# A change to a kernel

A Trainium2 kernel in raw Bass. Each change is traced through the code before it is run; then its result is given, and at the end why.

## The inputs

From the reference program:

~~~python
D_MODEL = 1024
BATCH = 1
SEQ = 1024
DEPTH = 1
DEC_BATCH = 8
DEC_SEQ = 4
PAST_LEN = 8192
PAGE_SIZE = 128
HEAD_DIM = 64
N_HEADS = 8
D_ATTN = N_HEADS * HEAD_DIM
D_CONV = D_MODEL - D_ATTN
CONV_WIDTH = 3
WINDOWS = (128, 512, 2048)
DILATIONS = (1, 4, 16)
MAX_WINDOW = max(WINDOWS)
Q_BLOCK = 128
D_IN = 3 * D_ATTN + 3 * D_CONV
D_FF = -(-8 * D_MODEL // (3 * 256)) * 256
RMS_EPS = 1e-6
ATTN_SCALE = HEAD_DIM ** -0.5
NEG_INF = -1e30
kernel_name = "hymba_longnet_shortconv_step"
_drawn_inputs = setup_inputs
def setup_inputs(seed: int = 0) -> dict:
    key = jax.random.key(seed)
    ks = jax.random.split(key, 16)
    f32 = jnp.float32
    n_buf = min(MAX_WINDOW, PAST_LEN)
    def nrm(k, shape, scale):
        return jax.random.normal(k, shape, f32) * scale
    return {
        'x_prompt': nrm(ks[0], (BATCH, SEQ, D_MODEL), 1.0),
        'x_sample': nrm(ks[1], (DEC_BATCH, DEC_SEQ, D_MODEL), 1.0),
        'state_attn_k': nrm(ks[2], (DEPTH, DEC_BATCH, n_buf, N_HEADS, HEAD_DIM), 1.0),
        'state_attn_v': nrm(ks[3], (DEPTH, DEC_BATCH, n_buf, N_HEADS, HEAD_DIM), 1.0),
        'state_conv': nrm(ks[4], (DEPTH, DEC_BATCH, CONV_WIDTH - 1, D_CONV), 1.0),
        'norm_mix_g': 1.0 + nrm(ks[5], (DEPTH, D_MODEL), 0.01),
        'w_in': nrm(ks[6], (DEPTH, D_MODEL, D_IN), D_MODEL ** -0.5),
        'w_conv': nrm(ks[7], (DEPTH, CONV_WIDTH, D_CONV), CONV_WIDTH ** -0.5),
        'w_out': nrm(ks[8], (DEPTH, D_ATTN + D_CONV, D_MODEL), (D_ATTN + D_CONV) ** -0.5),
        'norm_ffn_g': 1.0 + nrm(ks[9], (DEPTH, D_MODEL), 0.01),
        'w_gate': nrm(ks[10], (DEPTH, D_MODEL, D_FF), D_MODEL ** -0.5),
        'w_up': nrm(ks[11], (DEPTH, D_MODEL, D_FF), D_MODEL ** -0.5),
        'w_down': nrm(ks[12], (DEPTH, D_FF, D_MODEL), D_FF ** -0.5),
        'norm_final_g': 1.0 + nrm(ks[13], (D_MODEL,), 0.01),
    }
def setup_inputs(seed=0):
    import zlib
    import numpy as np
    out = dict(_drawn_inputs(seed))
    spreads = {}
    factors = {'norm_mix_g': 3.827,
     'norm_ffn_g': 39.864,
     'norm_final_g': 30.028,
     'state_attn_k': 2.942,
     'state_attn_v': 3.572}
    for name, (base, spread) in spreads.items():
        noise = np.random.default_rng([zlib.crc32(name.encode()), seed]).standard_normal(out[name].shape)
        drawn = base * np.exp(spread * noise) if base else spread * noise
        out[name] = __import__('jax').numpy.asarray(drawn.astype(out[name].dtype))
    for name, factor in factors.items():
        out[name] = (out[name] * factor).astype(out[name].dtype)
    return out
~~~

## The kernel

This version passes the check below. Parts that the changes do not touch are left out, as marked.

~~~python
from contextlib import ExitStack
import numpy as np
import concourse.bass as bass
from concourse import mybir
F32 = mybir.dt.float32
F32R = mybir.dt.float32r
I32 = mybir.dt.int32
I16 = mybir.dt.int16
ALU = mybir.AluOpType
ACT = mybir.ActivationFunctionType
AX = mybir.AxisListType
P = 128
D = 1024
KT = D // P
PROMPT = 1024
NB, NT = 8, 4
SAMP = NB * NT
# ... lines 18 to 33 left out
KEYS = 4 * FAR // 16 + PAST - FAR
# ... lines 35 to 50 left out
def f32(ap):
    return ap.bitcast(F32)
def build(nc, xT, w, gains, taps, conv_state, state_k, state_v, yT, kT, v_out, conv_tail):
    with ExitStack() as ctx:
        def sb(name, shape, dt=F32):
            return ctx.enter_context(nc.sbuf_tensor(name, shape, dt))
        def sem(name):
            return ctx.enter_context(nc.semaphore(name))
# ... lines 59 to 71 left out
        with nc.sbuf_tensor("early", [P, 2, 4, TOK], F32) as early:
            pass
        with nc.sbuf_tensor("combo_b", [P, 2, 2, 4 * HT], F32R) as combo_b:
# ... lines 75 to 80 left out
        with ExitStack() as ffn:
# ... lines 82 to 84 left out
            with nc.sbuf_tensor("norms", [P, 3, 4, HT], F32) as norms:
# ... lines 86 to 118 left out
        A22, S4 = (tuple(combo_b[:, q, x, :].rearrange("p (k t) -> p k t", k=4) for x in range(2)) for q in range(2))
        A21 = S1
        S3 = tuple(combo_c[:, x, :].rearrange("p (k t) -> p k t", k=4) for x in range(2))
        MOVING = {"P1": A11, "P2": A12, "P3": S4, "P4": A22, "P5": S1, "P6": S2, "P7": S3}
        y11, y12, y21 = (norms[:, i, :, :] for i in range(3))
        s3_f, y22 = (early[:, 1, 2 * x:2 * x + 2, :].rearrange("p k t -> p (k t)").rearrange("p (k t) -> p k t", k=4)
# ... lines 125 to 146 left out
        u_s = u_c[:, 2 + PROMPT:].rearrange("p (b t) -> p b t", b=NB)
        count8 = work[:, 3220:4244]
        bias_h = [[work[:, 0:1024], work[:, TOK:TOK + 1024]],
                  [out32[:, :, :].rearrange("p a t -> p (a t)")[:, 0:1024], work[:, 2 * TOK:2 * TOK + 1024]]]
        key_age, key_a, key_b = (work[:, 960 * i:960 * i + 960] for i in range(3))
        key_t, key_n = (work[:, 2880 + 480 * i:3360 + 480 * i].bitcast(I16) for i in range(2))
        k_ring = [resid[:, 4 * ROW * i:4 * ROW * (i + 1)].rearrange("p (j n) -> p j n", j=4) for i in range(2)]
        key_bias = resid[:, 8 * ROW:8 * ROW + KEYS + 2 * SAMP]
        v_ring = [v_buf[:, i, :].rearrange("p (j n) -> p j n", j=4) for i in range(2)]
        s_row = out32[:, :, :].rearrange("p a t -> p (a t)")[:, 0:ROW]
        o_b = resid[:, 0:512]
        stack = [resid[:, 5376:8448], late[:, 1, 4:8, :].rearrange("p k t -> p (k t)")[:, 0:3072]]
        st_q = [s[:, 0:1024] for s in stack]
        st_k = [s[:, 1024:2048] for s in stack]
        st_v = [s[:, 2048:3072].rearrange("p (k e) -> p k e", k=KT) for s in stack]
        late_p = late[:, 0, 4:8, :].rearrange("p k t -> p (k t)")
        p_turn = [[v_buf[:, b, :].rearrange("p (k t) -> p k t", k=KT) for b in range(2)],
                  [late_p[:, 2048 * b:2048 * b + 2048].rearrange("p (k t) -> p k t", k=KT) for b in range(2)]]
        recip = [[q_blk[:, t, 4 * h:4 * h + 4, :].rearrange("p b x -> p (b x)") for h in range(2)] for t in range(4)]
        o_mixed = [s_turn[:, 4 + 2 * b:6 + 2 * b, :].rearrange("p a t -> p (a t)") for b in range(2)]
        def prow(t, h):
            i = t % KT
            n = P * (i + 1)
            if i == 0:
                return out32[:, :, :].rearrange("p a t -> p (a t)")[:, 1024 + P * h:1024 + P * h + P]
            if i == 1:
                return s_turn[:, 2 * h:2 * h + 2, :].rearrange("p a t -> p (a t)")
            base, room = ((3840, 768), (0, 896), (1792, 1024))[(i - 2) % 3]
            return resid[:, base + room * h:base + room * h + n]
        ps = ctx.enter_context(nc.psum_tensor("ps", [P, 8, 512], F32))
        q_d = nc.dram_tensor("q_d", [4, P, TOK], F32).ap()
        consts_in, part_in = sem("consts_in"), sem("part_in")
        x_in = [sem(f"x_in{k}") for k in range(KT)]
        w_in = [sem(f"w_in{i}") for i in range(STAGE)]
        rows_stored = [sem(f"rows_stored{i}") for i in range(OUT_RING)]
        k_ld, v_ld = [sem("k_ld0"), sem("k_ld1")], [sem("v_ld0"), sem("v_ld1")]
        qk_in, v_in = [sem("qk_in0"), sem("qk_in1")], [sem("v_in0"), sem("v_in1")]
        x2_in = [sem(f"x2_in{k}") for k in range(KT)]
# ... lines 185 to 191 stand in the diff
        cols_summed, col_mean, col_root, col_rec = (sem(n) for n in ("cols_summed", "col_mean", "col_root", "col_rec"))
        spread, last_ss = sem("spread"), sem("last_ss")
        conv_lo, q_zeroed = sem("conv_lo"), sem("q_zeroed")
        ss_done = sem("ss_done")
        half_cols, half_spread = sem("half_cols"), sem("half_spread")
        job_done, gate_done, down_done = sem("job_done"), sem("gate_done"), sem("down_done")
        s_scored, s_turned, s_pv, s_chan = sem("s_scored"), sem("s_turned"), sem("s_pv"), sem("s_chan")
        scored, turned, pv_done = sem("scored"), sem("turned"), sem("pv_done")
        sq_done, root, hi_done = sem("sq_done"), sem("root"), sem("hi_done")
        row_copied, val_copied, h_copied, conv_hi = sem("row_copied"), sem("val_copied"), sem("h_copied"), sem("conv_hi")
        s_exped, s_copied = sem("s_exped"), sem("s_copied")
        exped, act_copied, mix_hi, v_kept = sem("exped"), sem("act_copied"), sem("mix_hi"), sem("v_kept")
        h_sq = sem("h_sq")
        half_hi, half_root = sem("half_hi"), sem("half_root")
        p1_kept, u2_kept, p7_kept, silu1, silu2, hid_hi1, hid_hi2 = (
            sem(n) for n in ("p1_kept", "u2_kept", "p7_kept", "silu1", "silu2", "hid_hi1", "hid_hi2"))
        dve_chain = sem("dve_chain")
        half_mean, half_rec, half_diag = sem("half_mean"), sem("half_rec"), sem("half_diag")
        mean_sq, y_done, last_done = sem("mean_sq"), sem("y_done"), sem("last_done")
        kept, own_put = sem("kept"), sem("own_put")
        c_used, b_used, tail_done = sem("c_used"), sem("b_used"), sem("tail_done")
        s_biased, s_weighed, s_kept, s_mixed = sem("s_biased"), sem("s_weighed"), sem("s_kept"), sem("s_mixed")
        biased, rec_done = sem("biased"), sem("rec_done")
        dve_copied, mixed, mix_lo = sem("dve_copied"), sem("mixed"), sem("mix_lo")
        h_done, h_ss = sem("h_done"), sem("h_ss")
        last_cols, last_mean, last_root, last_rec, last_diag, last_spread = (
            sem(n) for n in ("last_cols", "last_mean", "last_root", "last_rec", "last_diag", "last_spread"))
        t_made, gate1, gate2, up2, hidden1, hidden2, hid_lo1, hid_lo2, added, dve_lo = (
            sem(n) for n in ("t_made", "gate1", "gate2", "up2", "hidden1", "hidden2", "hid_lo1", "hid_lo2", "added", "dve_lo"))
        block = ctx.enter_context(nc.Block())
        def cols(c):
            return slice(CH * c, CH * (c + 1))
        def half(h):
            return slice(HT * h, HT * (h + 1))
        def quarter(c):
            return slice(QC * c, QC * (c + 1))
        def two_banks(b):
# ... lines 229 to 236 left out
        def half_unit(f, product):
# ... lines 238 to 240 left out
            return {"P1": g[:, 0:512], "P2": g[:, 512:1024], "P6": t2, "P7": u[:, 0:512], "P5": t1,
                    "P4": g[:, 512:1024], "P3": u[:, 512:1024]}[product]
# ... lines 243 to 261 left out
        def _(sp):
# ... lines 263 to 368 left out
            for i, (what, f) in enumerate(LOADS):
                if i < STAGE:
                    sp.wait_ge(w_split, 2 * (FFN0 - STAGE + i) + 2)
                elif i >= RAWS:
                    sp.wait_ge(half_split, raw_used(i - RAWS))
# ... lines 374 to 380 left out
        def _(pool):
# ... lines 382 to 386 left out
            def split(u, slot, stage, arrived, released, hi=None, lo=None):
# ... lines 388 to 394 left out
                pool.tensor_tensor(lo, w_stage[:, stage, :], f32(hi), ALU.subtract).then_inc(w_split, 1)
# ... lines 396 to 412 left out
            pool.tensor_tensor(w_lo[:, 0, 0:256], w_stage[:, 0, 0:256], f32(w_hi[:, 0, 0:256]), ALU.subtract
# ... lines 414 to 417 left out
            pool.tensor_tensor(w_lo[:, 0, 256:1024], w_stage[:, 0, 256:1024], f32(w_hi[:, 0, 256:1024]), ALU.subtract
# ... lines 419 to 429 left out
            def conv_low(p):
                pool.wait_ge(conv_hi, p + 1)
                pool.tensor_tensor(pair_lo[:, p, :], acc_c, f32(pair_hi[:, p, :]), ALU.subtract).then_inc(conv_lo, 1)
# ... lines 433 to 435 left out
                    conv_low((u - CONV0 - 5) // 3)
            def spread_reciprocals(t):
                pool.wait_ge(rec_done, t + 1)
                if t == 0:
                    pool.wait_ge(s_scored, 8)
                if t >= 4:
                    pool.wait_ge(turned, rec_fill((t - 4) // 2) + 1)
                for h in range(2):
                    x = 2 * (t % 4) + h
                    pool.tensor_scalar(recip[t % 4][h], ident[:, :], row_rec[:, x:x + 1], None, ALU.mult).then_inc(spread, 1)
            def mixed_low(u):
                g, q = u // 4, 256 * (u % 4)
                pool.wait_ge(mix_hi, u + 1)
                pool.tensor_tensor(act_lo[:, g, q:q + 256], o_mixed[u % 2], f32(act_hi[:, g, q:q + 256]),
                                   ALU.subtract).then_inc(mix_lo, 1)
            spread_reciprocals(0)
            spread_reciprocals(1)
            for t in range(2, STEPS):
                spread_reciprocals(t)
                if t == 4:
                    conv_low(3)
                if t % 2 == 0 and t >= 6:
                    mixed_low((t - 6) // 2)
                if t == KT:
                    straight(OUT0 + 1)
                if t == 2 * KT:
                    straight(OUT0 + 2)
            for u in range(STEPS // 2 - 3, STEPS // 2):
                mixed_low(u)
            def weight_low(f, product):
                pool.wait_ge(half_hi, SPLIT_NO[f, product])
                cols_ = half_slots(f, product)
                pool.tensor_tensor(w_lo_row[:, cols_], half_unit(f, product), f32(w_hi_row[:, cols_]), ALU.subtract
                                   ).then_inc(half_split, 1)
            def down_low(p, e):
                f = 2 * p + e
                pool.wait_ge(half_hi, SPLIT_NO["down", f])
# ... lines 473 to 478 stand in the diff
                raw_ready(pool, "up", f)
                if f > 1:
                    pool.wait_ge(half_split, max(SPLIT_NO[f - 1, "P5"], SPLIT_NO[f - 1, "P6"]))
                    pool.wait_ge(t_made, 4 * (f - 1))
                pool.tensor_tensor(t1, u[:, 0:512], g[:, 0:512], ALU.subtract).then_inc(t_made, 1)
                pool.wait_ge(t_made, 4 * f - 3)
                pool.tensor_tensor(t2, u[:, 512:1024], t1, ALU.subtract).then_inc(t_made, 1)
                pool.tensor_tensor(u[:, 0:512], u[:, 512:1024], u[:, 0:512], ALU.subtract).then_inc(t_made, 1)
            def last_weight_sum(f):
                g = raw("gate", f)
                pool.wait_ge(half_split, SPLIT_NO[f, "P2"])
                pool.wait_ge(t_made, 4 * f - 1)
                pool.tensor_tensor(g[:, 512:1024], g[:, 512:1024], t2, ALU.subtract).then_inc(t_made, 1)
            def second_hidden(f):
                pool.wait_ge(silu2, f + 1)
                pool.wait_ge(up2, f)
                pool.tensor_tensor(b2, b2, b3, ALU.mult).then_inc(hidden2, 1)
            def hidden_low1(f):
                pool.wait_ge(hid_hi1, f + 1)
                hi, lo = (hidden_tile(x, f)[:, half(0)].rearrange("p (x t) -> p x t", x=2) for x in range(2))
                pool.tensor_tensor(lo, b1[f % 2], f32(hi), ALU.subtract).then_inc(hid_lo1, 1)
            def hidden_low2(f):
                pool.wait_ge(hid_hi2, f + 1)
                hi, lo = (hidden_tile(x, f)[:, half(1)].rearrange("p (x t) -> p x t", x=2) for x in range(2))
                pool.tensor_tensor(lo, b2, f32(hi), ALU.subtract).then_inc(hid_lo2, 1)
            pool.wait_ge(pv_done, STEPS // 2)
            for u in range(OUT0 + 3, FFN0):
                straight(u)
            weight_low(0, "G")
            weight_low(0, "U")
# ... lines 509 to 514 stand in the diff
            weight_low(1, "P4")
            weight_low(1, "P6")
            weight_low(2, "P2")
            weight_low(1, "P5")
            weight_sums(2)
            weight_low(2, "P7")
            hidden_low2(0)
            weight_low(2, "P6")
            hidden_low1(0)
            last_weight_sum(2)
            weight_low(1, "P3")
            second_hidden(1)
            weight_low(2, "P5")
            hidden_low2(1)
            weight_low(2, "P4")
            weight_low(2, "P3")
            hidden_low1(1)
            for f in range(2, FT):
                p = f // 2 - 1
                if f > 2:
                    weight_low(f, "P3")
                if f == FT - 1:
                    down_low(PAIRS - 2, 0)
                    down_low(PAIRS - 2, 1)
                    second_hidden(f)
                    hidden_low2(f)
                    hidden_low1(f)
                    down_low(PAIRS - 1, 0)
                    down_low(PAIRS - 1, 1)
                elif f % 2 == 0 and f < FT - 2:
                    down_low(p, 0)
                    down_low(p, 1)
                    weight_sums(f + 1)
                    weight_low(f + 1, "P1")
                    second_hidden(f)
                    hidden_low2(f)
                    weight_low(f + 1, "P2")
                    last_weight_sum(f + 1)
                    hidden_low1(f)
                    for product in ("P6", "P7", "P5", "P4"):
                        weight_low(f + 1, product)
                else:
# ... lines 557 to 560 left out
                    for product in ("P6", "P7", "P5"):
# ... lines 562 to 574 left out
        def _(pe):
            def unit_ready(u):
                pe.wait_ge(w_split, 2 * u + 2)
            def three_pass(out, unit_slot, k, wcols, rhs_hi, rhs_lo, first, last):
                hi, lo = w_hi[:, unit_slot, wcols], w_lo[:, unit_slot, wcols]
                pe.matmul(out, hi, rhs_hi, start=first, stop=False)
# ... lines 581 to 634 left out
            def sample_turn(b):
                first, own = SAMP * (1 - b), KEYS * b
                pe.wait_ge(s_exped, b + 1)
                for i in range(KBLK):
                    mm = pe.transpose(ps[:, i // 4, P * (i % 4):P * (i % 4) + P],
                                      s_row[:, first + P * i:first + P * i + P], ident[:, :])
# ... lines 641 to 865 left out
                    mm = pe.matmul(ps[:, bank, o:o + P], ones[:, :], diag[:, (3 * c + x) % 8, :], start=True, stop=True)
                mm.then_inc(last_spread, 1)
            def half_columns(h):
                pe.wait_ge(h_ss, HALF_END[h])
                for x in range(2):
                    for i, o in enumerate(HALF_TILES):
                        at = HT * h + QC * x + o
                        mm = pe.matmul(ps[:, 4, 3 * x + i:3 * x + i + 1], ssum_o[:, at:at + P], ones[:, 0:1],
                                       start=True, stop=True)
                mm.then_inc(half_cols, 1)
            def half_rows(h):
                pe.wait_ge(half_diag, 6 * h + 6)
                for x in range(2):
                    for i, o in enumerate(HALF_TILES):
                        mm = pe.matmul(ps[:, RSTD_BANK[h] + x, o:o + P], ones[:, :], diag_h[:, 3 * x + i, :],
                                       start=True, stop=True)
                mm.then_inc(half_spread, 1)
            for j in range(2, OUT_JOBS):
                out_job(j)
                if j == COLUMNS_BEHIND:
                    half_columns(0)
                if j == ROWS_BEHIND:
                    half_rows(0)
            def plain_job(product):
                bank = {"G1": 6, "U1": 2, "G2": 0, "U2": 2}[product]
                pe.wait_ge(half_split, SPLIT_NO[0, product[0]])
                if product == "G1":
                    pe.wait_ge(y_done, KT)
                elif product == "U1":
                    pe.wait_ge(h_done, OUT_JOBS)
                elif product == "G2":
                    pe.wait_ge(y_done, 2 * KT)
                else:
                    pe.wait_ge(hidden1, 1)
                first, second = (A11, A12) if product[1] == "1" else (A21, A22)
                at = half_slots(0, product[0])
                hi, lo = w_hi_row[:, at], w_lo_row[:, at]
                for x in range(2):
# ... lines 904 to 910 stand in the diff
                            half_rows(1)
                        x_hi, x_lo = first if k < 4 else second
                        wk = slice(P * k, P * k + P)
                        pe.matmul(out, hi[:, wk], x_hi[:, k % 4, tk], start=(k == 0), stop=False)
                        pe.matmul(out, hi[:, wk], x_lo[:, k % 4, tk], start=False, stop=False)
                        mm = pe.matmul(out, lo[:, wk], x_hi[:, k % 4, tk], start=False, stop=(k == KT - 1))
                mm.then_inc(gate_done, 1)
            def gate_job(f, product):
                bank = {"P2": 4, "P4": 0, "P7": 0}.get(product, 6 if f % 2 else 2)
                pe.wait_ge(half_split, SPLIT_NO[f, product])
                if product == "P1":
                    if f == 1:
                        pe.wait_ge(silu1, 1)
                    elif f == 2:
                        pe.wait_ge(hidden2, 1)
                    elif f % 2 == 0 or f == FT - 1:
                        pe.wait_ge(hidden1, f - 1)
                elif product == "P2":
                    if f == 1:
                        pe.wait_ge(half_mean, 2)
                        pe.wait_ge(h_ss, OUT_JOBS)
                    else:
                        pe.wait_ge(gate1, f - 1)
                elif product == "P7":
                    if f == 1:
                        pe.wait_ge(silu2, 1)
                    else:
                        pe.wait_ge(gate2, f - 1)
                elif product == "P6":
                    pe.wait_ge(p1_kept, f)
                elif product == "P5":
                    pe.wait_ge(u2_kept, f)
                elif product == "P3":
                    pe.wait_ge(up2, f)
                elif product == "P4":
                    pe.wait_ge(p7_kept, f)
                at = half_slots(f, product)
                hi, lo = w_hi_row[:, at], w_lo_row[:, at]
                x_hi, x_lo = MOVING[product]
                first = product in ("P1", "P2", "P7")
                for x in range(2):
# ... lines 952 to 954 left out
                    for k in range(4):
                        if f == 1 and x == 0 and product in FIRST_LOWS:
                            pe.wait_ge(dve_lo, FIRST_LOWS[product] + k + 1)
                        wk = slice(P * k, P * k + P)
                        pe.matmul(out, hi[:, wk], x_hi[:, k, tk], start=(k == 0 and first), stop=False, skip_group_check=not first)
                        pe.matmul(out, hi[:, wk], x_lo[:, k, tk], start=False, stop=False, skip_group_check=not first)
                        mm = pe.matmul(out, lo[:, wk], x_hi[:, k, tk], start=False, stop=(k == 3), skip_group_check=not first)
                mm.then_inc(gate_done, 1)
            def down(p):
                last, bank = p == PAIRS - 1, 2 if p == PAIRS - 2 else 6
                pe.wait_ge(half_split, SPLIT_NO["down", 2 * p + 1])
# ... lines 966 to 1009 left out
        def _(act):
# ... lines 1011 to 1015 left out
            def combo_high(which, y, k, made):
                act.wait_ge(y_done, made)
                copy(which[0][:, k, :], y[:, k, :]).then_inc(hi_done, 1)
# ... lines 1019 to 1107 left out
            def square(which, j):
                n, c = H_ORDERS[which][j]
                act.wait_ge(h_done, OUT_JOBS * which + j + 1)
                if which == 0 and j >= 1:
                    act.wait_ge(h_ss, j)
                if which == 0 and j == 0:
                    act.wait_ge(act_copied, copied_through(STEPS, 0))
                    act.wait_ge(dve_copied, copied_through(STEPS - 1, 1))
                if which == 1 and j >= 6:
                    act.wait_ge(last_ss, j - 5)
                if which == 0:
                    act.activation(ps[:, 5, 0:QC], res[:, n, quarter(c)], ACT.Square).then_inc(h_sq, 1)
                else:
                    act.activation(sq6[j % 6], res[:, n, cols(c)], ACT.Square).then_inc(h_sq, 1)
            def bank_of(f):
                return 6 if f % 2 else 2
            def keep_p1(f):
                act.wait_ge(gate_done, GATE_NO[f, "P1"])
                if f >= 2:
                    act.wait_ge(hid_lo1, f - 1)
                copy(b1[f % 2], two_banks(bank_of(f))).then_inc(p1_kept, 1)
            def keep_u2(f):
                act.wait_ge(gate_done, GATE_NO[f, "P6"])
                act.wait_ge(hid_lo2, f)
                copy(b2, two_banks(bank_of(f))).then_inc(u2_kept, 1)
            def keep_p7(f):
                act.wait_ge(gate_done, GATE_NO[f, "P7"])
                if f > 1:
                    act.wait_ge(hidden2, f)
                copy(b3, two_banks(0)).then_inc(p7_kept, 1)
            def silu_first(f):
                if f:
                    act.wait_ge(gate1, f)
                    act.activation(b1[f % 2], b1[f % 2], ACT.Silu).then_inc(silu1, 1)
                else:
                    act.wait_ge(gate_done, GATE_NO[0, "G1"])
                    act.wait_ge(half_spread, 2)
                    act.activation(b1[0], two_banks(6), ACT.Silu).then_inc(silu1, 1)
            def silu_second(f):
                if f:
                    act.wait_ge(gate2, f)
                    act.activation(b2, b2, ACT.Silu).then_inc(silu2, 1)
                else:
                    act.wait_ge(gate_done, GATE_NO[0, "G2"])
                    act.activation(b2, two_banks(0), ACT.Silu).then_inc(silu2, 1)
            def hidden_free(f):
                if f == FT - 1:
                    act.wait_ge(gate_done, GATE_NO[f, "P1"])
# ... lines 1156 to 1165 stand in the diff
                copy(hidden_tile(0, f)[:, half(0)].rearrange("p (x t) -> p x t", x=2), b1[f % 2]).then_inc(hid_hi1, 1)
            def hidden_high2(f):
                act.wait_ge(hidden2, f + 1)
                hidden_free(f)
                copy(hidden_tile(0, f)[:, half(1)].rearrange("p (x t) -> p x t", x=2), b2).then_inc(hid_hi2, 1)
            def weight_high(f, product):
                free_slots(act, POS[f, product], 1 if f else 2)
                if product in ("G", "P1", "P2"):
                    raw_ready(act, "gate", f)
                elif product in ("U", "P3"):
                    raw_ready(act, "up", f)
                else:
                    act.wait_ge(t_made, 4 * (f - 1) + ("P5", "P6", "P7", "P4").index(product) + 1)
                copy(w_hi_row[:, half_slots(f, product)], half_unit(f, product)).then_inc(half_hi, 1)
            def down_high(p, e):
                f, pos = 2 * p + e, DOWN_POS[p] + 2 * e
                if f == FT - 1:
                    act.wait_ge(gate_done, GATE_NO[f, "P2"])
                else:
                    free_slots(act, pos, 2)
                raw_ready(act, "down", f)
                copy(last_hi if f == FT - 1 else w_hi_row[:, slots(pos, 2)], raw("down", f)).then_inc(half_hi, 1)
            def half_sqrt(h):
                act.wait_ge(half_mean, h + 1)
                act.activation(r_half[:, h, :], r_half[:, h, :], ACT.Sqrt).then_inc(half_root, 1)
            def half_diagonals(h):
                act.wait_ge(half_rec, h + 1)
                if h:
                    act.wait_ge(half_spread, h)
                for i in range(3):
                    act.activation(diag_h[:, i, :], ident[:, :], ACT.Copy, scale=r_half[:, h, i:i + 1]).then_inc(half_diag, 1)
            for j in range(COLUMNS_BEHIND + 1):
                square(0, j)
            half_sqrt(0)
            half_diagonals(0)
            for j in range(COLUMNS_BEHIND + 1, ROWS_BEHIND + 1):
                square(0, j)
            for k in range(4):
                combo_high(A11, y11, k, Y11_AT[k])
            square(0, ROWS_BEHIND + 1)
            for k in range(4):
                combo_high(A12, y12, k, Y12_AT[k])
            for j in range(ROWS_BEHIND + 2, OUT_JOBS - 2):
                square(0, j)
                if j == OUT_JOBS - 4:
                    weight_high(0, "G")
            square(0, OUT_JOBS - 2)
            weight_high(0, "U")
            square(0, OUT_JOBS - 1)
            half_sqrt(1)
            half_diagonals(1)
            weight_high(1, "P1")
            weight_high(1, "P2")
            silu_first(0)
            for k in range(4):
                combo_high(A21, y21, k, Y21_AT[k])
            for k in range(4):
                combo_high(A22, y22, k, Y22_AT[k])
            weight_high(1, "P7")
            keep_p1(1)
            weight_high(2, "P1")
            for k in range(4):
                combo_high(S3, s3_f, k, S3_AT[k])
            silu_second(0)
            weight_high(1, "P4")
            weight_high(1, "P6")
            for k in range(4):
                combo_high(S2, y11, k, S2_AT[k])
            weight_high(2, "P2")
            weight_high(1, "P5")
            act.wait_ge(gate_done, GATE_NO[0, "U2"])
            for k in range(2):
                combo_high(S1, y21, k, S1_AT[k])
            keep_p7(1)
# ... lines 1240 to 1246 stand in the diff
            hidden_high2(0)
            hidden_high1(0)
            keep_u2(1)
            weight_high(2, "P6")
            keep_p1(2)
            silu_second(1)
            weight_high(1, "P3")
            weight_high(2, "P5")
            hidden_high2(1)
            weight_high(2, "P4")
            weight_high(2, "P3")
            hidden_high1(1)
            for f in range(2, FT):
                p, odd = f // 2 - 1, f % 2 == 1 and f < FT - 1 or f == FT - 2
                if f > 2:
                    keep_p1(f)
                    weight_high(f, "P3")
                silu_first(f)
                if odd:
                    weight_high(f + 1, "P1")
                keep_u2(f)
                if odd:
                    weight_high(f + 1, "P2")
                else:
                    down_high(PAIRS - 2 if f == FT - 1 else p, 0)
                keep_p7(f)
                if odd:
                    weight_high(f + 1, "P6")
                    weight_high(f + 1, "P7")
                else:
                    down_high(PAIRS - 2 if f == FT - 1 else p, 1)
                silu_second(f)
                if odd:
                    weight_high(f + 1, "P5")
                elif f < FT - 1:
                    weight_high(f + 1, "P1")
                hidden_high2(f)
# ... lines 1284 to 1289 left out
                elif not odd:
                    for product in ("P2", "P6", "P7", "P5", "P4"):
# ... lines 1292 to 1310 left out
        def _(dve):
# ... lines 1312 to 1336 left out
            def key_steps():
# ... lines 1338 to 1344 left out
                yield chain(dve.tensor_scalar(own, own, 1.0, None, ALU.subtract))
# ... lines 1346 to 1374 left out
            def combo_low(first, y, which, k):
                dve.wait_ge(hi_done, first + k + 1)
                dve.tensor_tensor(which[1][:, k, :], y[:, k, :], f32(which[0][:, k, :]), ALU.subtract).then_inc(dve_lo, 1)
            def raw_low(k):
                dve.wait_ge(raw_hi, k + 1)
                dve.scalar_tensor_tensor(act_lo[:, k, :], res[:, k, :], g_sb[:, 0, k:k + 1], f32(act_hi[:, k, :]),
                                         ALU.mult, ALU.subtract).then_inc(raw_lo, 1)
# ... lines 1382 to 1397 left out
            dve.tensor_tensor(w_lo[:, 1, :], w_stage[:, 1, :], f32(w_hi[:, 1, :]), ALU.subtract).then_inc(w_split, 1)
# ... lines 1399 to 1527 left out
            def biased_scores(t, h):
                i, x = t % KT, 2 * (t % 4) + h
                n = P * (i + 1)
                first = 512 * min(score_halves(t))
                dve.tensor_tensor_reduce(
                    prow(t, h), ps[:, 2 * h:2 * h + 2, :].rearrange("p a b -> p (a b)")[:, first:first + n],
# ... lines 1534 to 1550 left out
            def sample_mixed():
# ... lines 1552 to 1555 left out
                dve.tensor_tensor(act_lo[:, 0:4, PROMPT:TOK], o_s[:, :, :], f32(act_hi[:, 0:4, PROMPT:TOK]),
                                  ALU.subtract).then_inc(s_mixed, 1)
# ... lines 1558 to 1615 left out
            def add_product(which, j):
                n, c = H_ORDERS[which][j]
                if which == 0:
# ... lines 1619 to 1639 left out
            def second_up(f):
                dve.wait_ge(gate_done, GATE_NO[f, "P5"])
# ... lines 1642 to 1647 left out
            def first_hidden(f):
                dve.wait_ge(gate_done, GATE_NO[f, "P3" if f else "U1"])
                dve.wait_ge(silu1, f + 1)
                dve.tensor_tensor(b1[f % 2], two_banks(6 if f % 2 else 2), b1[f % 2], ALU.mult).then_inc(hidden1, 1)
            def plain_hidden():
                dve.wait_ge(gate_done, GATE_NO[0, "U2"])
                dve.wait_ge(silu2, 1)
                dve.tensor_tensor(b2, two_banks(2), b2, ALU.mult).then_inc(hidden2, 1)
            def add_down(p, i):
                n, c = divmod(i, NC)
                bank = 2 if p == PAIRS - 2 else 6
                dve.wait_ge(down_done, 24 * p + i + 1)
                dve.tensor_tensor(res[:, n, cols(c)], ps[:, bank + i % 2, 0:CH], res[:, n, cols(c)],
                                  ALU.add).then_inc(added, 1)
            for j in range(COLUMNS_BEHIND + 1):
                add_product(0, j)
                add_squares(j)
            half_means(0)
            half_reciprocals(0)
            for j in range(COLUMNS_BEHIND + 1, ROWS_BEHIND + 1):
                add_product(0, j)
                add_squares(j)
            for y, a, first in ((y11, A11, 0), (y12, A12, 4)):
                normal(y, 0, first, 0)
                normal(y, 1, first + 1, 0)
                combo_low(first, y, a, 0)
                normal(y, 2, first + 2, 0)
                combo_low(first, y, a, 1)
                normal(y, 3, first + 3, 0)
                combo_low(first, y, a, 2)
                combo_low(first, y, a, 3)
                if first == 0:
                    add_product(0, ROWS_BEHIND + 1)
                    add_squares(ROWS_BEHIND + 1)
            for j in range(ROWS_BEHIND + 2, OUT_JOBS):
                add_product(0, j)
                add_squares(j)
            half_means(1)
# ... lines 1686 to 1705 stand in the diff
            combo_low(16, s3_f, S3, 0)
            combined(s3_f, y11, y21, 2, ALU.subtract, Y21_AT[2])
            combo_low(16, s3_f, S3, 1)
            combined(s3_f, y11, y21, 3, ALU.subtract, Y21_AT[3])
# ... lines 1710 to 1720 stand in the diff
            plain_hidden()
            for k in range(4):
                combo_low(20, y11, S2, k)
            for k in range(4):
                combo_low(24, y21, S1, k)
            for k in range(4):
                combined(y12, y12, y11, k, ALU.subtract, S2_AT[k])
            for k in range(4):
                combo_low(28, y12, S4, k)
            second_gate(1)
            second_up(1)
            first_hidden(1)
            for f in range(2, FT):
                first_gate(f)
                second_up(f)
                second_gate(f)
                first_hidden(f)
                if f % 2 == 0 and f < FT - 2:
                    for i in range(NC * KT):
                        add_down(f // 2 - 1, i)
            for i in range(NC * KT):
                add_down(PAIRS - 2, i)
            def last_means(c):
                dve.wait_ge(last_cols, c + 1)
                sums = ps[:, c, 0:3] if c < NC - 1 else ps[:, 2:5, 0]
                dve.tensor_scalar(r_last[:, 3 * c:3 * c + 3], sums, 1.0 / D, EPS, ALU.mult, ALU.add
                                  ).then_inc(last_mean, 1)
            def last_reciprocals(c):
                dve.wait_ge(last_root, c + 1)
                dve.reciprocal(r_last[:, 3 * c:3 * c + 3], r_last[:, 3 * c:3 * c + 3]).then_inc(last_rec, 1)
                if c == NC - 1:
                    dve.wait_ge(last_rec, c + 1)
                    dve.tensor_scalar(diag[:, (3 * c + 2) % 8, :], ident[:, :], r_last[:, 3 * c + 2:3 * c + 3], None,
                                      ALU.mult).then_inc(last_diag, 1)
            def last_normals(c, ks):
                dve.wait_ge(last_spread, c + 1)
                for k in ks:
                    dve.scalar_tensor_tensor(res[:, k, cols(c)], res[:, k, cols(c)], g_sb[:, 2, k:k + 1],
# ... lines 1759 to 1778 left out
        self.eng, self.sem, self.base, self.n = eng, sem, 0, 0
# ... lines 1780 to 1808 left out
PRODUCTS = ["P1", "P2", "P6", "P7", "P5", "P4", "P3"]
FIRST_GATES = [(0, "G1"), (0, "U1"), (1, "P1"), (1, "P2"), (0, "G2"), (0, "U2"), (1, "P7"), (2, "P1"), (1, "P4"), (1, "P6"),
               (2, "P2"), (1, "P5"), (2, "P7"), (2, "P6"), (1, "P3"), (2, "P5"), (2, "P4"), (2, "P3")]
FIRST_POS = {(0, "G"): 0, (0, "U"): 2, (1, "P1"): 4, (1, "P2"): 5, (1, "P7"): 10, (2, "P1"): 11, (1, "P4"): 6, (1, "P6"): 7,
             (2, "P2"): 8, (1, "P5"): 9, (2, "P7"): 12, (2, "P6"): 13, (1, "P3"): 14, (2, "P5"): 15, (2, "P4"): 16, (2, "P3"): 17}
# ... lines 1814 to 1826 left out
LOAD = {what: i for i, what in enumerate(LOADS)}
POS, DOWN_POS, GATE_NO, SPLIT_NO, GATE_AT, DOWN_AT = {}, {}, {}, {}, {}, {}
def lay_out():
    pos, splits = 0, 0
    for i, what in enumerate([w for w in ORDER if w[0] != "down"]):
        GATE_NO[what] = i + 1
    for what in ORDER:
        if what[0] == "down":
            pos += what[1] == PAIRS - 1
            DOWN_POS[what[1]] = pos
            assert pos % SLOTS in (0, 1, 2, 4)
            for x in range(4):
                DOWN_AT[pos + x] = 24 * what[1] + 12 * (x % 2) + 12
            for e in range(2):
                SPLIT_NO["down", 2 * what[1] + e] = splits = splits + 1
            pos += 4
        elif what[0] == 0:
            if what[1][1] == "1":
                POS[0, what[1][0]] = at = FIRST_POS[0, what[1][0]]
                SPLIT_NO[0, what[1][0]] = splits = splits + 1
                GATE_AT[at] = GATE_AT[at + 1] = GATE_NO[0, what[1][0] + "2"]
                pos += 2
        else:
            POS[what] = FIRST_POS.get(what, pos)
            GATE_AT[POS[what]] = GATE_NO[what]
            SPLIT_NO[what] = splits = splits + 1
            pos += 1
lay_out()
def raw_used(i):
    what, f = LOADS[i]
    if what == "down":
        return SPLIT_NO["down", f]
    if f == 0:
        return SPLIT_NO[0, "G" if what == "gate" else "U"]
    if what == "gate":
        return SPLIT_NO[f, "P4"]
    return max(SPLIT_NO[f, "P3"], SPLIT_NO[f, "P7"])
MADE = [(n, k) for n in ("y11", "y12", "y21", "y22", "s3") for k in range(4)] + [
# ... lines 1865 to 1871 stand in the diff
LAST_ROWS_BEHIND = [13, 21]
LAST_TILES = [0, P, CH - P]
LAST_RING = 5
def last_bank(i):
    return 3 + i % LAST_RING
def jobs_through(u):
    if u < QK_UNITS:
        return QK_ORDER.index((u, NC - 1)) + 1
    if u < CONV0:
        return QK_JOBS + V_JOBS
    if u < OUT0:
        return QK_JOBS + V_JOBS + NC * (u - CONV0 + 1)
    return IN_JOBS + OUT_ORDER.index((u - OUT0, 3)) + 1
def conv_bank(cj):
    return {CONV_JOBS - 2: 3, CONV_JOBS - 1: 7}.get(cj, 3 + cj % CONV_RING)
def conv_before(cj):
    return max(b for b in range(-CONV_RING, cj) if conv_bank(b) == conv_bank(cj))
def kept_through(j):
    return sum((2 if n < 4 else 1) for n, c in QK_ORDER[:j + 1] if c == NC - 1)
ROWS_STORED = [len(range(s, QK_JOBS + V_JOBS, OUT_RING)) for s in range(OUT_RING)]
def fills():
    out = []
    for t in range(STEPS):
        i = t % KT
        out += [(t, h, 0, min(i + 1, 4)) for h in range(2)]
        if i >= 4:
            out += [(t, h, 4, i - 3) for h in range(2)]
        if t >= 2 and t % 2 == 0:
            out.append((t, 2, 0, 2))
    return out + [(STEPS, 2, 0, 2)]
def rec_fill(u):
    return FILLS.index((2 * u + 2, 2, 0, 2))
FILLS = fills()
def fills_through(t):
    return sum(1 for f in FILLS if f[0] <= t)
def copies(f):
    by = 1 if FILLS[f][2] else 0
    return by, sum(1 for g in FILLS[:f + 1] if (1 if g[2] else 0) == by)
# ... lines 1910 to 1969 left out
~~~

## The check

Each version is built for the chip and then run in the instruction-level simulator with its race detector on. The run must end, and the outputs must be finite and agree with the reference within bounds. A version can fail by a data race, a semaphore race, a deadlock, NaN or inf, wrong values, a read of memory that it has not written, or a refusal by the build. The simulator fills memory that was never written with NaN and refuses most reads of bytes that still belong to an earlier tile.

## Change 1, to the kernel above

~~~diff
--- before.py
+++ after.py
@@ -185,7 +185,7 @@
         y_out = sem("y_out")
         made = sem("made")
         w_split, part_split = sem("w_split"), sem("part_split")
-        half_split = sem("half_split")
+        half_split, pool_lo = sem("half_split"), sem("pool_lo")
         raw_in = [sem(f"raw_in{i}") for i in range(RAWS)]
         pool_chain = sem("pool_chain")
         raw_hi, raw_lo, sq_added = sem("raw_hi"), sem("raw_lo"), sem("sq_added")
@@ -473,6 +473,9 @@
                 cols_ = slots(DOWN_POS[p] + 2 * e, 2)
                 hi, lo = (last_hi, last_lo) if f == FT - 1 else (w_hi_row[:, cols_], w_lo_row[:, cols_])
                 pool.tensor_tensor(lo, raw("down", f), f32(hi), ALU.subtract).then_inc(half_split, 1)
+            def first_low(first, y, which, k):
+                pool.wait_ge(hi_done, first + k + 1)
+                pool.tensor_tensor(which[1][:, k, :], y[:, k, :], f32(which[0][:, k, :]), ALU.subtract).then_inc(pool_lo, 1)
             def weight_sums(f):
                 g, u = raw("gate", f), raw("up", f)
                 raw_ready(pool, "gate", f)
@@ -509,6 +512,10 @@
             weight_sums(1)
             weight_low(1, "P1")
             weight_low(1, "P2")
+            for k in range(4):
+                first_low(8, y21, A21, k)
+            for k in range(4):
+                first_low(12, y22, A22, k)
             last_weight_sum(1)
             weight_low(1, "P7")
             weight_low(2, "P1")
@@ -904,7 +911,7 @@
                     out, tk = ps[:, bank + x, 0:QC], slice(QC * x, QC * x + QC)
                     for k in range(KT):
                         if product[0] == "G" and x == 0:
-                            pe.wait_ge(dve_lo, (k if product == "G1" else KT + k) + 1)
+                            pe.wait_ge(dve_lo if product == "G1" else pool_lo, k + 1)
                         if product == "G1" and (x, k) == (0, 5):
                             half_columns(1)
                         if product == "G1" and (x, k) == (1, 5):
@@ -1156,10 +1163,10 @@
                 elif f >= 3:
                     act.wait_ge(down_done, 24 * ((f - 3) // 2 + 1))
                 elif f == 0:
-                    act.wait_ge(dve_lo, 28)
+                    act.wait_ge(dve_lo, 20)
                     act.wait_ge(y_done, 32)
                 else:
-                    act.wait_ge(dve_lo, 32)
+                    act.wait_ge(dve_lo, 24)
             def hidden_high1(f):
                 act.wait_ge(hidden1, f + 1)
                 hidden_free(f)
@@ -1240,7 +1247,8 @@
             for k in range(2, 4):
                 combo_high(S1, y21, k, S1_AT[k])
             silu_first(1)
-            act.wait_ge(dve_lo, 20)
+            act.wait_ge(dve_lo, 12)
+            act.wait_ge(pool_lo, 8)
             for k in range(4):
                 combo_high(S4, y12, k, S4_AT[k])
             weight_high(2, "P7")
@@ -1686,20 +1694,12 @@
             half_reciprocals(1)
             normal(y21, 0, 0, 1)
             normal(y21, 1, 1, 1)
-            combo_low(8, y21, A21, 0)
             normal(y21, 2, 2, 1)
-            combo_low(8, y21, A21, 1)
             normal(y21, 3, 3, 1)
-            combo_low(8, y21, A21, 2)
             normal(y22, 0, 4, 1)
-            combo_low(8, y21, A21, 3)
             normal(y22, 1, 5, 1)
-            combo_low(12, y22, A22, 0)
             normal(y22, 2, 6, 1)
-            combo_low(12, y22, A22, 1)
             normal(y22, 3, 7, 1)
-            combo_low(12, y22, A22, 2)
-            combo_low(12, y22, A22, 3)
             first_hidden(0)
             combined(s3_f, y11, y21, 0, ALU.subtract, Y21_AT[0])
             combined(s3_f, y11, y21, 1, ALU.subtract, Y21_AT[1])
@@ -1710,11 +1710,15 @@
             combo_low(16, s3_f, S3, 2)
             combo_low(16, s3_f, S3, 3)
             first_gate(1)
+            dve.wait_ge(pool_lo, 1)
             combined(y21, y21, y22, 0, ALU.add, Y22_AT[0])
+            dve.wait_ge(pool_lo, 2)
             combined(y21, y21, y22, 1, ALU.add, Y22_AT[1])
             combined(y11, y21, y11, 0, ALU.subtract, S1_AT[0])
+            dve.wait_ge(pool_lo, 3)
             combined(y21, y21, y22, 2, ALU.add, Y22_AT[2])
             combined(y11, y21, y11, 1, ALU.subtract, S1_AT[1])
+            dve.wait_ge(pool_lo, 4)
             combined(y21, y21, y22, 3, ALU.add, Y22_AT[3])
             combined(y11, y21, y11, 2, ALU.subtract, S1_AT[2])
             combined(y11, y21, y11, 3, ALU.subtract, S1_AT[3])
@@ -1865,7 +1869,7 @@
     ("s1", 0), ("s1", 1), ("s2", 0), ("s1", 2), ("s2", 1), ("s1", 3), ("s2", 2), ("s2", 3)] + [("s4", k) for k in range(4)]
 Y11_AT, Y12_AT, Y21_AT, Y22_AT, S1_AT, S2_AT, S3_AT, S4_AT = ([MADE.index((n, k)) + 1 for k in range(4)] for n in (
     "y11", "y12", "y21", "y22", "s1", "s2", "s3", "s4"))
-FIRST_LOWS = {"P7": 16, "P6": 20, "P5": 24, "P3": 28}
+FIRST_LOWS = {"P7": 8, "P6": 12, "P5": 16, "P3": 20}
 BIAS_BEHIND = [6, 7, 11, 12, 19, 20]
 OUT_BANKS = 4
 LAST_COLUMNS_BEHIND = [10, 18]
~~~

### Trace

1. Hunks in the order of the diff.
- Semaphores: `pool_lo` is added beside `half_split`.
- Pool helper: `first_low` waits `hi_done`, writes `which[1][:, k, :]` and increments `pool_lo`.
- Pool stream: eight `first_low` calls (A21, then A22) stand between `weight_low(1, "P2")` and `last_weight_sum(1)`.
- PE `plain_job`: G2 waits `pool_lo` k+1 instead of `dve_lo` 8+k+1.
- ACT `hidden_free`: `dve_lo` 28 becomes 20, and 32 becomes 24.
- ACT before S4: `dve_lo` 20 becomes 12, plus `pool_lo` 8.
- DVE: eight `combo_low` calls on A21 and A22 are removed.
- DVE: waits on `pool_lo` 1 to 4 are put before the four `combined(y21, y21, y22, k, ...)`.
- `FIRST_LOWS` drops by 8 in each entry.

2. `pool_lo` is one more semaphore against the 256 the Trainium skill's overview gives a NeuronCore, of which some are reserved. The printed names, with their short lists, come to roughly 130 to 140. Some list lengths are left out. No memory is added.

3. Recount of `dve_lo`. DVE now runs A11 (1-4), A12 (5-8), S3 (9-12), S2 (13-16), S1 (17-20), S4 (21-24). `MOVING` gives P7:S3, P6:S2, P5:S1, P3:S4, so the bases are 8, 12, 16, 20. They equal the new `FIRST_LOWS`. For P7, k=0 waits 9, k=2 waits 11 and k=3 waits 12. For P3, k=3 waits 24, the last increment. G1 waits 1 to 8, which are still A11 and A12. The first argument of `combo_low` is a `hi_done` base, not a `dve_lo` base. ACT still makes A11, A12, A21, A22, S3, S2, S1, S4, so 16, 20, 24 and 28 remain right.

4. G2. A21 comes first in Pool, with `hi_done` 9 to 12 and `pool_lo` 1 to 4; then A22, with 13 to 16 and 5 to 8. PE takes `first if k < 4 else second` with (A21, A22). At k=0 it waits 1, at k=4 it waits 5 (A22 block 0), at k=7 it waits 8. Each `pool_lo` value follows the matching ACT copy, so the high half is ready too. The waits run only for x=0, but x=1 follows on the same queue. U2 and (1, "P4") have no low wait of their own; `FIRST_GATES` places both after G2, so all eight values have been waited for.

5. Does Pool form a cycle? First, what Pool needs: `first_low(8, y21, A21, 0)` needs `hi_done` 9. ACT reaches it after `weight_high(1, "P1")`, `weight_high(1, "P2")` and `silu_first(0)`, which needs G1 and `half_spread` 2. G1 needs the G split, which Pool performs earlier, and `dve_lo` 1 to 8, which DVE makes before its out-job tail. `combo_high` then needs y21 and y22 from `normal`, which no longer waits behind any A21 or A22 low on DVE. Pool therefore gets `hi_done` 16 without anything that follows in its own stream.

6. What waits for Pool behind those calls? `weight_high(1, "P7")` needs `t_made` 3, made by `weight_sums(1)` before them. `weight_high(1, "P4")` needs 4, from `last_weight_sum(1)` after them; ACT meets this after A22 has been copied. PE (1, "P1") and (1, "P2") need splits already issued, and G2 needs only the eight lows. DVE `first_gate(1)` can therefore finish before its `pool_lo` waits. ACT waits `pool_lo` 8 long after making `hi_done` 16. No cycle results on the printed lines. The `half_split` increments keep their order, so `SPLIT_NO` stands.

7. Overwrite of y21. Pool reads `y[:, k, :]` while DVE later runs `combined(y21, y21, y22, k, ...)`, which writes y21. The waits of 1, 2, 3 and 4 stand before k=0, 1, 2 and 3, and those values are exactly the four A21 reads. Does DVE still wait for ACT's reads of y21, now that the removed lows took waits on `hi_done` with them? `combo_low(16, s3_f, S3, 3)` waits `hi_done` 20 before any of these writes, and 20 includes A21 and A22.

8. Overwrite of y22. Pool reads it at `pool_lo` 5 to 8, and the four DVE waits do not cover that. `combined` only reads y22. Who overwrites it? `early` is closed, then `combo_b` is opened, and both take 33792 bytes per partition if HT is TOK/2 (TOK=1056). S4 can then lie over `early[:, 1]`: S4 high over s3_f, S4 low over y22. ACT waits `dve_lo` 12 (all S3 lows) and `pool_lo` 8 before `combo_high(S4, ...)`. DVE writes S4 low only after `hi_done` 29, which follows that ACT wait. The alias is therefore covered in both halves, for the old reader DVE and the new reader Pool.

9. Overwrite of A21 low. `A21 = S1`. DVE writes S1 low after `hi_done` 25 and up. ACT precedes those copies with `act.wait_ge(gate_done, GATE_NO[0, "U2"])`. U2 is after G2, and G2 waited for all Pool writes. Both the write by Pool and the reads by PE are finished first.

10. Earlier tenants of A21 low and A22 low. Their allocation lines are left out. The removed `combo_low` had the same `hi_done` 9 to 16 wait. Pool lacks DVE's queue position, but `hi_done` 9 follows ACT's wait on `y_done`, which follows DVE's y21 normal and everything DVE completed before it. Later DVE operations that may now overlap in time include the remaining normals, `first_hidden(0)`, the s3 combinations and `first_gate(1)`. A21 must live until U2 and A22 until P4, so buffers written by those operations already had to be separate from them.

11. `y_done` for s3 used to imply that A21/A22 lows were done. ACT uses it to write S3 high. S3 cannot share y21 or y22, since both are read afterwards for s1, nor A21 and A22, which PE still reads. S2 high has the same argument up to s1 k=3, and y22's remaining Pool reads concern only its own storage, traced in step 8. The lost implication does not expose a printed write.

12. `hidden_free`. For f=0, 28 meant all S1 lows, now 20; for f=1, 32 meant all S4 lows, now 24. ACT meets both after its `pool_lo` 8 wait, so a hidden tile laid over y21, y22 or A21 also has Pool's reads behind it. `y_done` 32 is unchanged, as the order of `MADE` is.

13. Legality and counting. All operands of `first_low` are SBUF (`norms`, `early`, the combo buffers), so the ban on GpSimd touching PSUM does not apply. The form, an F32R output with `f32(hi)` subtracted, matches `hidden_low1` on Pool. Pool reads what DVE and ACT wrote, both through completed semaphores; no `first_low` reads another's output, so the warning about unsynchronised Q7 cores has no case here. `pool_lo` has one incrementing engine.

14. Weighing. Counts, queue cycle, the y21 overwrite and the aliases all close. The riskiest new access is Pool's read of y22, which S4 later covers; `act.wait_ge(pool_lo, 8)` closes it. What remains is the hidden part of `combined`, `normal` and the allocations. The forecast is that this version passes.

Verdict before the run: it passes the check (chance of passing: 88 in 100).

### Result

The version passed the check. It also gave the right result on a Trainium2 chip.

## Why change 1 passed

A near version failed with a data race:

~~~text
RaceCondition: Single-core race (core 0)
WRITE(norms) without proper synchronization with prior op READ(norms) which is Pool instruction #196, but this WRITE is only synchronized with Pool instructions through #195.
Prior Instruction I-845 :  PL TensorTensor wait:S[hi_done]>=9 out=[dt.float32r@combo_set+8448:[[16896, 128], [1, 528]]] in=[dt.float32@norms_set+4224:[[6336, 128], [1, 528]], dt.float32@combo_set:[[16896, 128], [1, 528]]] op=AluOpType.subtract  update:S[pool_lo]++1
[cut]
~~~

From that version to this one:

~~~diff
--- before.py
+++ after.py
@@ -1711,9 +1711,13 @@
             combo_low(16, s3_f, S3, 3)
             first_gate(1)
+            dve.wait_ge(pool_lo, 1)
             combined(y21, y21, y22, 0, ALU.add, Y22_AT[0])
+            dve.wait_ge(pool_lo, 2)
             combined(y21, y21, y22, 1, ALU.add, Y22_AT[1])
             combined(y11, y21, y11, 0, ALU.subtract, S1_AT[0])
+            dve.wait_ge(pool_lo, 3)
             combined(y21, y21, y22, 2, ALU.add, Y22_AT[2])
             combined(y11, y21, y11, 1, ALU.subtract, S1_AT[1])
+            dve.wait_ge(pool_lo, 4)
             combined(y21, y21, y22, 3, ALU.add, Y22_AT[3])
             combined(y11, y21, y11, 2, ALU.subtract, S1_AT[2])
~~~

The riskiest place is the in-place sum `combined(y21, y21, y22, k, ...)` on DVE. Earlier, the A21 lows that read `y21` were on the same DVE queue, ahead of that write. The Trainium skill calls that queue strict FIFO. That order let DVE's own waits on `y_done` cover the lows' reads; once `first_low(8, y21, A21, k)` does the read on Pool, they cover it no longer. `hi_done` up to 20, which DVE has waited for by then, does not say that Pool's low is finished.

The near version's message names that read: Pool, waiting `hi_done` 9, with input `norms_set+4224`. This is `y21` block 0, since 2 x 4 x 528 = 4224. The write to `norms` was synchronized with Pool only through #195, while the read is #196. The message does not print the writer; it is likely `combined(y21, y21, y22, 0, ...)`.

Exactly four lines differ: `dve.wait_ge(pool_lo, 1)` to `dve.wait_ge(pool_lo, 4)`, each before the sum that overwrites its block. `pool_lo` rises on completion of each low, A21 first, so value k+1 covers block k. The deciding rule, a wait on the reader's completion before another engine overwrites its input, comes from the message and the two orders of code. The later overwrites, S4 over the storage of `y22` and S1 over A21, stand behind `act.wait_ge(pool_lo, 8)` and the U2 wait.

The trace in hindsight. The forecast was right. Step 7 decided it: it paired `pool_lo` 1 to 4 with the four in-place writes of `y21`, the place where the near version raced. 

Recounted: the `dve_lo` groups end at 4, 8, 12, 16, 20 and 24. The `hi_done` values for A21 and A22 are 9 to 16, and both tensors in step 8 are 33792 bytes per partition. The message confirms a half-width of 528.

Step 2 estimated the semaphore count, and the accepted build settles that. Steps 8 and 10 to 12 leaned on left-out allocations or helper bodies. The pass shows no race there in the simulator, and the chip run gave the right result.

To carry over. When a read moves from the engine that later overwrites its source in place to another engine, check that the overwriting engine waits, before it overwrites each block, on a signal that shows the moved read complete, such as its own completion semaphore or a signal that follows a wait for it; the signal of the read's input alone does not cover it.
